# A change to a kernel

A Trainium2 kernel in raw Bass. Each change is traced through the code before it is run; then its result is given, and at the end why.

## The inputs

From the reference program:

~~~python
D_MODEL = 1024
BATCH = 1
SEQ = 256
DEPTH = 2
CHUNK = 64
N_A_LAYERS = max(1, DEPTH // 2)
N_B_LAYERS = DEPTH - N_A_LAYERS
N_HEADS = 16
HEAD_DIM = D_MODEL // N_HEADS
Q_BLOCK = 128
CONV_K = 31
N_EXPERTS = 16
N_GROUPS = 4
EXPERTS_PER_GROUP = N_EXPERTS // N_GROUPS
TOP_K = 2
D_EXPERT = D_MODEL
MOE_BLOCK = 256
ALPHA = (2.0 * DEPTH) ** 0.25
BETA = (8.0 * DEPTH) ** -0.25
LN_EPS = 1e-5
kernel_name = "yoco_conformer_fox_grouped_moe_deepnorm"
_drawn_inputs = setup_inputs
def setup_inputs(seed: int = 0) -> dict:
    key = jax.random.key(seed)
    ks = jax.random.split(key, 32)
    D, H, F, E = D_MODEL, N_HEADS, D_EXPERT, N_EXPERTS
    f32 = jnp.float32
    def nrm(i, shape, scale):
        return jax.random.normal(ks[i], shape, f32) * scale
    w_kvf = jnp.concatenate([
        nrm(20, (D, D), D ** -0.5),
        nrm(21, (D, D), BETA * D ** -0.5),
        nrm(22, (D, H), 0.1 * D ** -0.5)], axis=1)
    return {
        "x": nrm(0, (BATCH, SEQ, D), 1.0),
        "c": nrm(1, (BATCH, D), 1.0),
        "w_ada": nrm(2, (DEPTH, D, 6 * D), 0.1 * D ** -0.5),
        "b_ada": nrm(3, (DEPTH, 6 * D), 0.01),
        "ln_mix_g": 1.0 + nrm(4, (DEPTH, D), 0.02),
        "ln_mix_b": nrm(5, (DEPTH, D), 0.02),
        "ln_ffn_g": 1.0 + nrm(6, (DEPTH, D), 0.02),
        "ln_ffn_b": nrm(7, (DEPTH, D), 0.02),
        "w_pw1": nrm(8, (N_A_LAYERS, D, 2 * D), D ** -0.5),
        "b_pw1": nrm(9, (N_A_LAYERS, 2 * D), 0.01),
        "w_dw": nrm(10, (N_A_LAYERS, CONV_K, 1, D), CONV_K ** -0.5),
        "b_dw": nrm(11, (N_A_LAYERS, D), 0.01),
        "conv_ln_g": 1.0 + nrm(12, (N_A_LAYERS, D), 0.02),
        "conv_ln_b": nrm(13, (N_A_LAYERS, D), 0.02),
        "w_pw2": nrm(14, (N_A_LAYERS, D, D), BETA * D ** -0.5),
        "b_pw2": nrm(15, (N_A_LAYERS, D), 0.01),
        "w_ada_kv": nrm(16, (D, 2 * D), 0.1 * D ** -0.5),
        "b_ada_kv": nrm(17, (2 * D,), 0.01),
        "w_kvf": w_kvf,
        "b_f": 1.0 + 4.0 * jax.random.uniform(ks[23], (H,), f32),
        "w_q": nrm(24, (N_B_LAYERS, D, D), D ** -0.5),
        "w_o": nrm(25, (N_B_LAYERS, D, D), BETA * D ** -0.5),
        "router_w": nrm(26, (D, E), D ** -0.5),
        "router_b": nrm(27, (E,), 0.01),
        "w_gate": nrm(28, (DEPTH, E, D, F), D ** -0.5),
        "w_up": nrm(29, (DEPTH, E, D, F), D ** -0.5),
        "w_down": nrm(30, (DEPTH, E, F, D), BETA * F ** -0.5),
    }
def setup_inputs(seed=0):
    import zlib
    import numpy as np
    out = dict(_drawn_inputs(seed))
    spreads = {}
    factors = {'b_pw1': 3.617, 'conv_ln_g': 3.615, 'b_ada_kv': 4.046}
    for name, (base, spread) in spreads.items():
        noise = np.random.default_rng([zlib.crc32(name.encode()), seed]).standard_normal(out[name].shape)
        drawn = base * np.exp(spread * noise) if base else spread * noise
        out[name] = __import__('jax').numpy.asarray(drawn.astype(out[name].dtype))
    for name, factor in factors.items():
        out[name] = (out[name] * factor).astype(out[name].dtype)
    return out
~~~

## The kernel

This version passes the check below. Parts that the changes do not touch are left out, as marked.

~~~python
import collections
import math
from contextlib import ExitStack
import concourse.bass as bass
from concourse import mybir
F32 = mybir.dt.float32
I32 = mybir.dt.int32
ALU = mybir.AluOpType
ACT = mybir.ActivationFunctionType
AX = mybir.AxisListType
P = 128
BANK = 512
SLOTS = 32
# ... lines 14 to 17 left out
def trunk_kernel(nc, x, c, w_ada, b_ada, ln_mix_g, ln_mix_b, ln_ffn_g, ln_ffn_b,
# ... lines 19 to 21 left out
    DEPTH, E, D, F = w_gate.shape
    SEQ = x.shape[1]
    TAPS = w_dw.shape[1]
    HEADS = b_f.shape[0]
    HD = D // HEADS
    GROUPS, PER = 4, 4
    TT = SEQ // P
    KD = D // P
# ... lines 30 to 33 left out
    assert (D, F, TT, HD, E, DEPTH) == (1024, 1024, 2, 64, GROUPS * PER, 2)
    QUART = D // STRIPS
# ... lines 36 to 59 left out
    home, earlier, visit, opens = [], [], [], {}
    waiting, last_in, visits = collections.deque(range(RING)), {}, collections.Counter()
    for i in range(LOADS):
        l = next((l for l, first in enumerate((L_MOE0, L_MOE1)) if first <= i < first + 6 * E), None)
        if l is not None and i == (L_MOE0, L_MOE1)[l] + RING:
            for s in range(RING, RING + EXTRA):
                waiting.appendleft(s)
                opens[i + s - RING] = l
# ... lines 68 to 72 left out
        earlier.append(None if i in opens else last_in.get(s))
# ... lines 74 to 76 left out
    def frees(index):
        experts = sum(min(max(index + 1 - first, 0), 6 * E) for first in (L_MOE0, L_MOE1))
        of_expert = any(first <= index < first + 6 * E for first in (L_MOE0, L_MOE1))
        return of_expert, experts if of_expert else index + 1 - experts
# ... lines 81 to 98 left out
    with ctx:
        def sb(name, shape, dt=F32):
            return ctx.enter_context(nc.sbuf_tensor(name, shape, dt))
        def sem(name):
            return ctx.enter_context(nc.semaphore(name))
        def slot(index):
            return ring[:, home[index], :] if home[index] < RING else spare
# ... lines 106 to 108 left out
        work = sb("work", [P, 7168 + KD * SEQ])
        hT = work[:, 7168:7168 + KD * SEQ].rearrange("p (k t) -> p k t", k=KD)
# ... lines 111 to 116 left out
        rw = sb("rw", [P, KD, E])
# ... lines 118 to 120 left out
        ident = sb("ident", [P, P])
        before = sb("before", [P, P])
        upto = sb("upto", [P, P])
        ones = sb("ones", [P, P])
        ones_d = sb("ones_d", [P, P])
        lane = sb("lane", [P, 32])
        cmask2 = sb("cmask2", [P, 2, P])
        slots = sb("slots", [P, SLOTS])
# ... lines 129 to 146 stand in the diff
        r_s = sb("r_s", [P, TT])
        r_n = sb("r_n", [P, E])
        r_start = sb("r_start", [P, E])
        place = [sb(f"place{i}", [P, TT]) for i in range(2)]
        late = [sb(f"late{i}", [P, TT]) for i in range(2)]
        share = [sb(f"share{i}", [P, TT]) for i in range(2)]
        blocks_i = sb("blocks_i", [1, E], I32)
        at = [0]
        def part(n, **kw):
            a = work[:, at[0]:at[0] + n]
            at[0] += n
            return a.rearrange(kw["to"], **{k: v for k, v in kw.items() if k != "to"}) if kw else a
        Xg = part(QUART)
        XT = part(QUART, to="p (c s) -> p c s", c=NC)
        hh = part(QUART)
        MOST = SEQ // SLOTS
        hhT_all = part(MOST * QUART)
        hhT = part(QUART, to="p (c s) -> p c s", c=NC)
        yb = part(QUART)
        G = part(TT * SLOTS, to="p (t s) -> p t s", t=TT)
        GW = [part(TT * P, to="p (t r s) -> p t r s", t=TT, r=STRIPS) for _ in range(2)]
        GWT = part(SEQ)
        r_over = part(E * SEQ // SLOTS, to="p (e m) -> p e m", e=E)
# ... lines 170 to 177 stand in the diff
        colrows = part(D)
        brow = part(D)
        SG = part(2 * SEQ, to="p (b t) -> p b t", b=2)
        crstd = part(SEQ)
        taps4 = CV[:, KD - 1, :].rearrange("p (g k m) -> p g k m", g=4, k=KD)
        at[0] = 0
        KT = part(KD * SEQ, to="p (k t) -> p k t", k=KD)
        QT = part(KD * SEQ, to="p (k t) -> p k t", k=KD)
        V = part(TT * D, to="p (t d) -> p t d", t=TT)
        fz = part(SEQ)
        fe = part(SEQ)
        fl = part(SEQ)
        nfc = part(SEQ)
# ... lines 191 to 193 left out
        at[0] = 3 * KD * SEQ
        ltok = part(TT * HEADS, to="p (t h) -> p t h", t=TT)
        rmax, nmax, rsum, rinv = (part(2 * HEADS, to="p (i s) -> p i s", i=PAIRS) for _ in range(4))
        PRT = [hflat[:, 4 * 3 * P:5 * 3 * P], part(3 * P)]
# ... lines 198 to 200 left out
        PS = ctx.enter_context(nc.psum_tensor("PS", [P, 8, BANK], F32))
        B_GATE, B_UP, B_Y, B_M = 4, 5, 6, 7
# ... lines 203 to 210 left out
        consts = sem("consts")
# ... lines 212 to 244 left out
        cen_ready = sem("cen_ready")
        sq_ready = sem("sq_ready")
        var_done = sem("var_done")
        csd_ready = sem("csd_ready")
        cnorm_ready = sem("cnorm_ready")
        z_ready = sem("z_ready")
        y_ready = sem("y_ready")
# ... lines 252 to 257 stand in the diff
        sel_ready = sem("sel_ready")
        pos_done = sem("pos_done")
        routed = sem("routed")
        G_built = sem("G_built")
        GW_built = sem("GW_built")
        X_summed = sem("X_summed")
        X_copied = sem("X_copied")
        X_turned = sem("X_turned")
# ... lines 266 to 316 left out
                     ("conv", (1, 2), (20, 0), 6), ("u", 4), ("conv", (1, 2), (26, 6), 5),
                     ("conv", (2, 3), (11, 0), 4), ("u", 5), ("conv", (2, 3), (15, 4), 9), ("u", 6),
                     ("conv", (2, 3), (24, 13), 7), ("conv", (3, 4), (20, 0), 2), ("u", 7),
                     ("conv", (3, 4), (22, 2), 9), ("conv", (4,), (11,), 20))
        SHIFTS = 7
        def shifted(n):
            tile = hT[:, :, :].rearrange("p k t -> p (k t)")
            return tile[:, (n % SHIFTS) * SHIFTED:(n % SHIFTS + 1) * SHIFTED]
# ... lines 325 to 331 stand in the diff
        ROWS = 16 * 4
        SPREADS0 = 10
        COUNTED, WEIGHED = 4, 7
        block = ctx.enter_context(nc.Block())
        @block.sync
# ... lines 337 to 343 stand in the diff
                where = slot(index)
                if len(source.shape) == 3:
                    where = where.rearrange("p (k f) -> p k f", k=source.shape[1])
                else:
                    where = where.rearrange("p (q c f) -> p q c f", q=source.shape[1], c=NC)
                sp.dma_start(where, source).then_inc(landed[home[index]], 16)
            def load_wide(index, w):
                for j in range(ADA_G):
                    load(index + j, w[j])
            def load_pair(index, w):
                for h in range(2):
                    load(index + h, w[h])
            def load_experts(index, l):
                for e in range(E):
                    for m, w in enumerate((gate_h, up_h, down_h)):
                        for h in range(2):
                            load(index + 6 * e + 2 * m + h, w[l * E + e, h])
            sp.dma_start(cact[:, :], c.rearrange("o (p k) -> (o p) k", p=P)).then_inc(c_in, 16)
# ... lines 362 to 377 left out
        def _(pool):
# ... lines 379 to 381 left out
            pool.memset(ident[:, :], 0.0).then_inc(consts, 1)
            pool.memset(before[:, :], 1.0).then_inc(consts, 1)
            pool.memset(upto[:, :], 1.0).then_inc(consts, 1)
            pool.memset(cmask2[:, :, :], 0.0).then_inc(consts, 1)
            pool.memset(ones[:, :], 1.0).then_inc(consts, 1)
            pool.memset(ones_d[:, :], 1.0 / D).then_inc(consts, 1)
            pool.memset(plus1[:, :], 1.0).then_inc(consts, 1)
            pool.memset(eps[:, :], LN_EPS).then_inc(consts, 1)
            slots_i = hflat[:, 0:SLOTS].bitcast(I32)
            pool.iota(slots_i, [[1, SLOTS]], base=1, channel_multiplier=0).then_inc(consts, 1)
# ... lines 392 to 400 stand in the diff
            pool.affine_select(out=before[:, :], in_=before[:, :], compare_op=ALU.is_gt, fill=0.0, base=0,
                               pattern=[[1, P]], channel_multiplier=-1).then_inc(consts, 1)
            pool.affine_select(out=upto[:, :], in_=upto[:, :], compare_op=ALU.is_ge, fill=0.0, base=0,
                               pattern=[[1, P]], channel_multiplier=-1).then_inc(consts, 1)
            pool.affine_select(out=cmask2[:, 1, :], in_=cmask2[:, 1, :], compare_op=ALU.is_ge, fill=MASKED, base=0,
                               pattern=[[-1, P]], channel_multiplier=1).then_inc(consts, 1)
            pool.tensor_copy(slots[:, :], slots_i).then_inc(consts, 1)
# ... lines 408 to 413 stand in the diff
            pool.memset(plus1[0:64, 0:1], 0.0).then_inc(consts, 1)
            pool.wait_ge(consts, CONSTS - 5)
            pool.memset(plus1[64:P, 1:2], 0.0).then_inc(consts, 1)
            pool.wait_ge(consts, CONSTS - 4)
            for s in range(4):
                pool.tensor_copy(lane[32 * s:32 * s + 32, :], ident[32 * s:32 * s + 32, 32 * s:32 * s + 32]).then_inc(consts, 1)
            pool.wait_ge(consts, CONSTS)
            for h in range(2):
                pool.dma_start(rw[:, KH * h:KH * (h + 1), :],
                              router_w[HALF * h:HALF * (h + 1), :].rearrange("(p k) e -> p k e", p=P)).then_inc(router_in, 16)
            pool.dma_start(rbias[:, :], router_b.rearrange("(o e) -> o e", o=1).to_broadcast([P, E])).then_inc(router_in, 16)
# ... lines 425 to 430 left out
            for i, f in enumerate(CONV_PE):
                if i >= 2:
                    pool.wait_ge(shift_used, 4 * (i - 1))
                for q in range(4):
                    last = pool.tensor_tensor(stacks(i)[:, q], lane[:, :].unsqueeze(1).to_broadcast([P, FOURS, 32]),
                                              taps4[:, q, f, :].unsqueeze(2).to_broadcast([P, FOURS, 32]), ALU.mult)
# ... lines 437 to 454 left out
        def _(act):
# ... lines 456 to 463 left out
            for r, w in ((0, w_dw[0, :, 0, :]), (ROW_BA, b_pw1.rearrange("o (r d) -> (o r) d", r=2)), (ROW_BDW, b_dw),
                         (ROW_LNG, conv_ln_g), (ROW_LNB, conv_ln_b)):
                act.dma_start(colrows[r:r + w.shape[0], :], w).then_inc(colrows_in, 16)
# ... lines 467 to 474 left out
            def copy_hT():
                for b in (0, 2):
                    act.wait_ge(h_turned, 4 * turned[0] + b + 1)
                    act.activation(hT[:, 2 * b:2 * b + 2, :], PS[:, b, :].rearrange("p (k t) -> p k t", k=2),
                                   ACT.Copy).then_inc(hT_copied, 1)
                turned[0] += 1
            norms = [0]
            def layer_norm_root():
# ... lines 483 to 487 left out
                for t in range(TT):
# ... lines 489 to 491 left out
                        else:
                            y, dst = PS[:, 2 * t:2 * t + 2, :].rearrange("p b n -> p (b n)"), hs[:, t, :]
                    else:
                        y, dst = PS[:, 2 * t:2 * t + 2, :].rearrange("p b n -> p (b n)"), hs[:, t, :]
                    act.activation(dst, y, ACT.Copy).then_inc(y_read, 1)
                for t in range(TT):
                    act.wait_ge(ln_var, norms[0] + 1)
# ... lines 499 to 504 stand in the diff
                    act.wait_ge(X_summed, n + l)
                    act.activation(Xg, X_ps, ACT.Copy).then_inc(X_copied, 1)
                def hidden_of(n, j):
                    act.wait_ge(gate_done, n)
                    act.activation(hh, gate_ps, ACT.Silu).then_inc(sil_ready, 1)
                    take_x(n + 1)
                    act.wait_ge(hh_turned, n)
                    act.activation(hhT_all[:, bass.ds(j * QUART, QUART)], hhT_ps, ACT.Copy).then_inc(hhT_kept, 1)
                def result_of(n, j):
                    act.wait_ge(hhT_kept, n + 1)
                    act.activation(hhT.rearrange("p c s -> p (c s)"), hhT_all[:, bass.ds(j * QUART, QUART)],
                                   ACT.Copy).then_inc(hhT_copied, 1)
                    act.wait_ge(down_done, n)
                    act.activation(yb, y_ps, ACT.Copy).then_inc(yb_copied, 1)
# ... lines 519 to 539 left out
            def take_shifted(n):
# ... lines 541 to 543 left out
                act.activation(shifted(n), PS[:, 1 + n % 3, 0:SHIFTED], ACT.Copy).then_inc(shift_copied, 1)
# ... lines 545 to 560 left out
            for k in range(KD):
                act.wait_ge(cnorm_ready, k + 1)
                act.activation(hT[:, k, :], CV[:, k, :], ACT.Silu, bias=colv[:, k, ROW_LNB:ROW_LNB + 1],
# ... lines 564 to 569 left out
            for b in range(4):
                act.wait_ge(k_done, 1)
                act.activation(KT[:, 2 * b:2 * b + 2, :], PS[:, b, :].rearrange("p (k t) -> p k t", k=2),
                               ACT.Copy).then_inc(k_copied, 1)
# ... lines 574 to 578 left out
            for b in range(4):
                act.wait_ge(q_done, 1)
                act.activation(QT[:, 2 * b:2 * b + 2, :], PS[:, 4 + b, :].rearrange("p (k t) -> p k t", k=2),
                               ACT.Copy, scale=float(HD) ** -0.5).then_inc(q_copied, 1)
# ... lines 583 to 593 left out
            def take_pT(i):
# ... lines 595 to 597 left out
                act.activation(PRT[1], PS[:, 3, 0:3 * P], ACT.Copy).then_inc(pT_copied, 1)
            def take_o(i):
                act.wait_ge(o_done, i + 1)
                act.activation(hT[:, i, :], PS[:, i % 2, 0:SEQ], ACT.Copy).then_inc(o_copied, 1)
# ... lines 602 to 617 left out
        def _(pe):
            def quarter(index, k, n):
                return slot(index).rearrange("p (k f) -> p k f", k=n)[:, k, :]
            def arrived(index):
                pe.wait_ge(landed[home[index]], 16 * visit[index])
# ... lines 623 to 627 left out
            def ada_load(index, j, bank):
                arrived(index + j)
                for kk in range(2):
                    k = 2 * j + kk
                    for q in range(4):
                        last = pe.matmul(PS[32 * q:32 * q + 32, bank, :], crep[:, k, :],
                                         quarter(index + j, kk, 2)[:, q * BANK:(q + 1) * BANK],
                                         start=(k == 0), stop=(k == KD - 1), tile_position=(0, 32 * q))
                        if kk == q == 0:
# ... lines 637 to 642 left out
            def ada(index, bank):
                for j in range(ADA_G):
                    ada_load(index, j, bank)
# ... lines 646 to 665 left out
            def turn_h():
                n = hs_turned[0]
                pe.wait_ge(h_ready, 2 * n + 2)
                for b in range(4):
                    for k in (2 * b, 2 * b + 1):
                        for t in range(TT):
                            last = pe.transpose(PS[:, b, (k % 2) * SEQ + t * P:(k % 2) * SEQ + (t + 1) * P],
                                                hs[:, t, k * P:(k + 1) * P], ident[:, :])
# ... lines 674 to 676 left out
            def project(index, banks, done=None, chunk_ready=None):
                for h in range(2):
                    arrived(index + h)
                    for kk in range(KH):
                        k = KH * h + kk
                        if chunk_ready is not None:
                            pe.wait_ge(chunk_ready, k + 1)
                        for t in range(TT):
                            for q in range(2):
                                last = pe.matmul(PS[:, banks + 2 * t + q, :], hT[:, k, t * P:(t + 1) * P],
                                                 quarter(index + h, kk, KH)[:, q * BANK:(q + 1) * BANK],
# ... lines 688 to 695 left out
            def project_T(index, banks, done):
                for h in range(2):
                    arrived(index + h)
                    for kk in range(KH):
                        k = KH * h + kk
                        for f in range(KD):
                            last = pe.matmul(PS[:, banks + f // 2, (f % 2) * SEQ:(f % 2 + 1) * SEQ],
                                             quarter(index + h, kk, KH)[:, f * P:(f + 1) * P], hT[:, k, :],
                                             start=(k == 0 and f % 2 == 0), stop=(k == KD - 1),
                                             skip_group_check=True)
# ... lines 706 to 710 left out
                owed[0] = 1
            def norm_spreads(l, which, ada_index=None):
                spread_mod(modv[l], (2, 5)[which])
                if ada_index is not None:
                    pe.wait_ge(y_read, TT * (2 * l + which + 1))
                    ada(ada_index, 0)
                pe.wait_ge(rows_in[l], ROWS)
# ... lines 718 to 727 stand in the diff
                        behind(pe.matmul(PS[:, b, :], ident[0:1, 1:2].to_broadcast([1, P]), hs[0:1, 0, 0:BANK],
                                         start=True, stop=False, skip_group_check=True))
                if l > 0:
                    zero_sums()
                if l == 0:
                    for j in range(ADA_G // 2):
                        ada_load(L_ADA1_G0, j, B_Y)
                pe.wait_ge(sel_ready, l + 1)
                pe.matmul(PS[:, B_UP, 0:E], before[:, :], r_sel[:, 0, :], start=True, stop=True)
                pe.matmul(PS[:, B_UP, E:2 * E], ones[:, :], r_sel[:, 0, :], start=True, stop=False)
                pe.matmul(PS[:, B_UP, E:2 * E], before[:, :], r_sel[:, 1, :], start=False, stop=True)
                pe.matmul(PS[:, B_M, 0:E], ones[:, :], r_sel[:, 0, :], start=True, stop=False)
                pe.matmul(PS[:, B_M, 0:E], ones[:, :], r_sel[:, 1, :], start=False, stop=True).then_inc(pos_done, 1)
# ... lines 741 to 746 left out
                def sum_x(n):
                    pe.wait_ge(G_built, n + l)
                    for t in range(TT):
                        for q in range(STRIPS):
                            last = pe.matmul(X_ps[SLOTS * q:SLOTS * (q + 1), :], G[:, t, :],
                                             hs[:, t, q * QUART:(q + 1) * QUART], start=(t == 0),
                                             stop=(t == TT - 1), tile_position=(0, SLOTS * q),
                                             skip_group_check=True)
                    last.then_inc(X_summed, 1)
                def turn_x(n):
                    pe.wait_ge(X_copied, n + l)
                    for cc in range(NC):
                        last = pe.transpose(XT_ps[:, cc * P:(cc + 1) * P], Xg[:, cc * P:(cc + 1) * P], ident[:, :])
                    last.then_inc(X_turned, 1)
                def strips(load, h, rows, dst, signal):
                    arrived(load + h)
                    for kk in range(KH):
                        q, cc = divmod(KH * h + kk, NC)
                        for s in range(STRIPS):
                            last = pe.matmul(dst[SLOTS * s:SLOTS * (s + 1), :], rows[:, cc, SLOTS * q:SLOTS * (q + 1)],
                                             quarter(load + h, kk, KH)[:, QUART * s:QUART * (s + 1)],
                                             start=(h == 0 and kk == 0), stop=(h == 1 and kk == KH - 1),
                                             tile_position=(0, SLOTS * s), skip_group_check=True)
                    last.then_inc(signal, 1)
                def turn_hh(n):
                    pe.wait_ge(hh_ready, n)
                    columns = hh.rearrange("s (p c) -> s c p", c=NC)
                    for cc in range(NC):
                        last = pe.transpose(hhT_ps[:, cc * P:(cc + 1) * P], columns[:, cc, :], ident[:, :])
                    last.then_inc(hh_turned, 1)
                def turn_gw(n):
                    pe.wait_ge(GW_built, n)
                    for t in range(TT):
                        last = pe.transpose(GWT_ps[:, t * P:(t + 1) * P],
                                            GW[0][:, t, :, :].rearrange("p r s -> p (r s)"), ident[:, :])
                    last.then_inc(GW_turned, 1)
                def combine(n, closes=False):
                    pe.wait_ge(yb_copied, n)
                    pe.wait_ge(GWT_copied, n)
                    for t in range(TT):
                        for s in range(STRIPS):
                            last = pe.matmul(sums(t, s),
                                      GWT[SLOTS * s:SLOTS * (s + 1), t * P:(t + 1) * P],
                                      yb[SLOTS * s:SLOTS * (s + 1), :], start=False,
                                      stop=(closes and t == TT - 1), tile_position=(SLOTS * s, 0),
                                      skip_group_check=True)
# ... lines 793 to 815 left out
                for e in range(E):
                    blocks = pe.value_load(blocks_i[0:1, e:e + 1], min_val=1, max_val=MOST)
                    with pe.Fori(0, blocks):
                        hidden_of(pe.snap(n_pe) + 1, index + 6 * e)
                        pe.reg_add(n_pe, n_pe, 1)
                    with pe.Fori(0, blocks):
                        result_of(pe.snap(m_pe) + 1, index + 6 * e)
# ... lines 823 to 828 left out
            pe.wait_ge(consts, CONSTS)
# ... lines 830 to 833 left out
            for k in range(KD):
                last = pe.transpose(PS[:, B_Y, k * 40:k * 40 + NROWS], colrows[0:NROWS, k * P:(k + 1) * P],
                                    ident[0:NROWS, 0:NROWS])
            last.then_inc(cols_turned, 1)
            pe.wait_ge(cols_copied, 1)
            for q in range(4):
                for s in range(4):
                    of_shift = colv[:, :, s:TAPS:4]
                    last = pe.matmul(PS[32 * s:32 * s + 32, 1, 64 * q:64 * (q + 1)].rearrange("p (k m) -> p k m", k=KD)[:, :, 0:of_shift.shape[2]],
                                     ident[:, 32 * q:32 * q + 32], of_shift, start=True, stop=True,
                                     tile_position=(0, 32 * s), skip_group_check=True)
# ... lines 845 to 852 left out
            for f in range(KD):
                for g in range(2):
                    for j in range(4):
                        if f == g == 0:
                            arrived(L_PW1 + j)
                        for kk in range(2):
                            k = 2 * j + kk
                            last = pe.matmul(PS[:, f, g * SEQ:(g + 1) * SEQ],
                                             quarter(L_PW1 + j, kk, 2)[:, g * D + f * P:g * D + (f + 1) * P],
                                             hT[:, k, :], start=(k == 0), stop=(k == KD - 1), skip_group_check=True)
                            if f == KD - 1 and g == 1 and kk == 1 and j < 3:
# ... lines 864 to 868 left out
            def shift_u(i):
                f = CONV_PE[i]
                pe.wait_ge(u_ready, f + 1)
                for q in range(4):
# ... lines 873 to 875 left out
                    for s in range(4):
                        last = pe.matmul(PS[32 * s:32 * s + 32, 1 + n % 3, 0:SHIFTED], ident[:, 32 * q:32 * q + 32],
                                         U[:, f, s:s + SHIFTED], start=True, stop=True, tile_position=(0, 32 * s),
                                         skip_group_check=True)
                    last.then_inc(u_shifted, 1)
            def conv_fours(i):
# ... lines 882 to 884 left out
                for m in range(FOURS):
                    for q in range(4):
                        last = pe.matmul(PS[32 * q:32 * q + 32, f, 0:SEQ], stacks(i)[:, q, m, :],
                                         shifted(4 * i + q)[:, 4 * m:4 * m + SEQ], start=(m == 0), stop=(m == FOURS - 1),
                                         tile_position=(0, 32 * q), skip_group_check=True)
# ... lines 890 to 936 left out
            for k in range(KD):
                last = pe.matmul(PS[0:HEADS, 0, 0:SEQ], wf[:, k, :], hT[:, k, :], start=(k == 0), stop=(k == KD - 1))
# ... lines 939 to 946 left out
            for t in range(TT):
                last = pe.transpose(PS[:, 0, t * HEADS:(t + 1) * HEADS], fl[0:HEADS, t * P:(t + 1) * P],
                                    ident[0:HEADS, 0:HEADS])
# ... lines 950 to 953 left out
            for r in (0, HD):
                pe.matmul(PS[r:r + HEADS, 2, 0:P], ltok[:, 0, :], upto[:, :], start=True, stop=True,
                          tile_position=(0, r), skip_group_check=True)
                pe.matmul(PS[r:r + HEADS, 2, P:2 * P], ltok[:, 0, :], ones[:, :], start=True, stop=False,
                          tile_position=(0, r), skip_group_check=True)
                last = pe.matmul(PS[r:r + HEADS, 2, P:2 * P], ltok[:, 1, :], upto[:, :], start=False, stop=True,
                                 tile_position=(0, r), skip_group_check=True)
# ... lines 961 to 963 left out
            def scores(i):
                if i >= 2:
                    pe.wait_ge(exp_done, i - 1)
                for t in range(TT):
                    o, n = (0, P)[t], (t + 1) * P
                    for r in range(2):
                        h = slice(HD * r, HD * r + HD)
                        pe.matmul(PS[:, 4 + 2 * (i % 2) + r, o:o + n], QT[h, i, t * P:(t + 1) * P], KT[h, i, 0:n],
                                  start=True, stop=False, tile_position=(HD * r, 0), skip_group_check=True)
                    for r in range(2):
                        h = slice(HD * r, HD * r + HD)
                        one = HD * r + 2 * i + r
                        last = pe.matmul(PS[:, 4 + 2 * (i % 2) + r, o:o + n], ident[h, one:one + 1].to_broadcast([HD, P]),
                                         nfc[h, 0:n], start=False, stop=True, tile_position=(HD * r, 0),
                                         skip_group_check=True)
                last.then_inc(s_done, 1)
            def turn_probs(i):
# ... lines 981 to 983 left out
                for r in range(2):
                    for n in range(3):
                        last = pe.matmul(PS[:, 2 + r, n * P:(n + 1) * P], PR[:, i % 2, r, n * P:(n + 1) * P],
                                         diagonal(i, 2 * r + (0, 1, 1)[n]), start=True, stop=True, skip_group_check=True)
                last.then_inc(p_turned, 1)
            def weigh(i):
# ... lines 990 to 992 left out
                for n in range(3):
                    t, k = (0, 1, 1)[n], (0, 0, 1)[n]
                    for r in range(2):
                        h = 2 * i + r
                        last = pe.matmul(PS[HD * r:HD * r + HD, i % 2, t * P:(t + 1) * P], V[:, k, h * HD:(h + 1) * HD],
                                         PRT[r][:, n * P:(n + 1) * P], start=(n != 2), stop=(n != 1),
                                         tile_position=(0, HD * r), skip_group_check=True)
# ... lines 1000 to 1017 left out
        def _(dve):
            chain = [0]
            def link(ins):
                chain[0] += 1
                ins.then_inc(dchain, 1)
                dve.wait_ge(dchain, chain[0])
            turned, adas, spreads, norms, ys = [0], [0], [0], [0], [0]
            def copy_hT():
                for b in (1, 3):
                    dve.wait_ge(h_turned, 4 * turned[0] + b + 1)
                    dve.tensor_copy(hT[:, 2 * b:2 * b + 2, :],
                                    PS[:, b, :].rearrange("p (k t) -> p k t", k=2)).then_inc(hT_copied, 1)
                turned[0] += 1
            def add_ada(tile, g, bank):
                adas[0] += 1
                dve.wait_ge(ada_done, adas[0])
                dve.scalar_tensor_tensor(out=tile[:, g, :], in0=tile[:, g, :], scalar=plus1[:, g:g + 1],
                                         in1=PS[:, bank, :], op0=ALU.add, op1=ALU.add).then_inc(ada_added, 1)
# ... lines 1036 to 1051 left out
            def modulate():
# ... lines 1053 to 1057 left out
                for t in range(TT):
                    last = dve.tensor_tensor(chunks(t), by_chunk(xs[:, t, :]), by_chunk(row), ALU.mult)
# ... lines 1060 to 1062 left out
                for t in range(TT):
                    dve.tensor_tensor(chunks(t), chunks(t), by_chunk(row), ALU.add).then_inc(h_ready, 1)
# ... lines 1065 to 1068 left out
            def close_sublayer(ada_next=None, done=None):
                ys[0] += 1
                row = spread_banks()
                for t in range(TT):
                    dve.wait_ge(y_read, 2 * (ys[0] - 1) + t + 1)
                    last = dve.tensor_tensor(hs[:, t, :], hs[:, t, :], row, ALU.mult)
                last.then_inc(spread_used, 1)
                dve.wait_ge(spread_used, spreads[0])
                for t in range(TT):
                    last = dve.scalar_tensor_tensor(out=xs[:, t, :], in0=xs[:, t, :], scalar=ALPHA, in1=hs[:, t, :],
                                                    op0=ALU.mult, op1=ALU.add)
                link(last)
# ... lines 1081 to 1083 left out
                link(last)
                for t in range(TT):
                    dve.bn_aggr(mv[:, t, :], stats[:, t, :, :].rearrange("p q s -> p (q s)")).then_inc(ln_var, 1)
                norms[0] += 2
                dve.wait_ge(ln_sd, norms[0])
                link(dve.reciprocal(rstd[:, :], rstd[:, :]))
                for t in range(TT):
                    last = dve.tensor_scalar(xs[:, t, :], xs[:, t, :], mv[:, t, 0:1], rstd[:, t:t + 1],
                                             ALU.subtract, ALU.mult)
                link(last)
                if ada_next is not None:
# ... lines 1095 to 1107 stand in the diff
                dve.tensor_tensor(r_ex[:, :, :], r_p[:, :, :], r_s[:, :].unsqueeze(2).to_broadcast([P, TT, E]),
                                  ALU.subtract).then_inc(lmax_ready, 1)
                dve.wait_ge(lexp_ready, l + 1)
                link(dve.tensor_reduce(r_s[:, :], r_ex[:, :, :], AX.X, ALU.add))
                link(dve.reciprocal(r_s[:, :], r_s[:, :]))
                link(dve.tensor_tensor(r_p[:, :, :], r_ex[:, :, :], r_s[:, :].unsqueeze(2).to_broadcast([P, TT, E]), ALU.mult))
# ... lines 1114 to 1126 stand in the diff
                link(dve.tensor_tensor(wg, wg, gb, ALU.mult))
                link(dve.tensor_reduce(r_s[:, :], r_w[:, :, :], AX.X, ALU.add))
                link(dve.reciprocal(r_s[:, :], r_s[:, :]))
                link(dve.tensor_tensor(r_wn[:, :, 0:E], r_w[:, :, :], r_s[:, :].unsqueeze(2).to_broadcast([P, TT, E]), ALU.mult))
                dve.memset(GWT, 0.0).then_inc(none_pending, 1)
                if l == 0:
                    dve.memset(yb, 0.0).then_inc(none_pending, 1)
                dve.wait_ge(none_pending, 2 + l)
# ... lines 1135 to 1140 left out
                link(dve.tensor_tensor(r_over[:, :, :], PS[:, B_M, 0:E].unsqueeze(2).to_broadcast([P, E, SEQ // SLOTS]),
                                       limits[:, :].unsqueeze(1).to_broadcast([P, E, SEQ // SLOTS]), ALU.is_gt))
                link(dve.tensor_reduce(r_n[:, :], r_over[:, :, :], AX.X, ALU.add))
                dve.tensor_copy(blocks_i[:, :], r_n[0:1, :]).then_inc(counted, 1)
                link(dve.tensor_tensor(r_before[:, :, :], ahead[:, :, :],
                                       r_n[:, :].unsqueeze(1).to_broadcast([P, E, E]), ALU.mult))
                link(dve.tensor_reduce(r_start[:, :], r_before[:, :, :], AX.X, ALU.add))
                link(dve.scalar_tensor_tensor(out=r_pos[:, :, :],
                                              in0=PS[:, B_UP, 0:TT * E].rearrange("p (t e) -> p t e", t=TT), scalar=1.0,
                                              in1=r_start[:, :].unsqueeze(1).to_broadcast([P, TT, E]),
                                              op0=ALU.add, op1=ALU.add))
                link(dve.tensor_tensor(r_pos[:, :, :], r_pos[:, :, :], r_sel[:, :, :], ALU.mult))
                dve.tensor_reduce(place[0][:, :], r_pos[:, :, :], AX.X, ALU.max).then_inc(counted, 1)
                dve.tensor_reduce(place[1][:, :], r_pos[:, :, :], AX.X, ALU.add).then_inc(counted, 1)
                dve.wait_ge(counted, COUNTED * l + 3)
                dve.tensor_tensor(place[1][:, :], place[1][:, :], place[0][:, :], ALU.subtract).then_inc(counted, 1)
                dve.wait_ge(counted, COUNTED * (l + 1))
                dve.sem_inc(routed, 1)
                def build_G(n):
# ... lines 1160 to 1163 left out
                    for t in range(TT):
                        last = dve.scalar_tensor_tensor(out=G[:, t, :], in0=slots[:, :], scalar=place[1][:, t:t + 1],
                                                        in1=G[:, t, :], op0=ALU.is_equal, op1=ALU.add)
                    last.then_inc(G_built, 1)
                def build_GW(n):
                    every = slots[:, :].unsqueeze(1).to_broadcast([P, STRIPS, SLOTS])
                    for i in range(2):
                        for t in range(TT):
                            last = dve.tensor_scalar(GW[i][:, t, :, :], every, late[i][:, t:t + 1], share[i][:, t:t + 1],
                                                     ALU.is_equal, ALU.mult)
                    last.then_inc(GW_begun, 1)
                    dve.wait_ge(GW_begun, n)
                    dve.tensor_tensor(GW[0], GW[0], GW[1], ALU.add).then_inc(GW_built, 1)
# ... lines 1177 to 1179 left out
                def hidden_of(n):
                    for i in range(2):
                        last = dve.tensor_scalar(place[i][:, :], place[i][:, :], float(SLOTS), None, ALU.subtract)
# ... lines 1183 to 1187 left out
                    dve.tensor_tensor(hh, hh, up_ps, ALU.mult).then_inc(hh_ready, 1)
                    take_xT(n + 1)
                def result_of(n):
                    build_GW(n)
                    for i in range(2):
                        last = dve.tensor_scalar(late[i][:, :], late[i][:, :], float(SLOTS), None, ALU.subtract)
# ... lines 1194 to 1201 left out
                dve.tensor_tensor(r_hit[:, :, :], r_pos[:, :, :],
                                  place[0][:, :].unsqueeze(2).to_broadcast([P, TT, E]), ALU.is_equal).then_inc(weighed, 1)
                dve.wait_ge(weighed, WEIGHED * l + 1)
                dve.tensor_tensor(r_hit[:, :, :], r_hit[:, :, :], r_wn[:, :, :], ALU.mult).then_inc(weighed, 1)
                dve.wait_ge(weighed, WEIGHED * l + 2)
                dve.tensor_reduce(share[0][:, :], r_hit[:, :, :], AX.X, ALU.add).then_inc(weighed, 1)
                dve.tensor_tensor(r_wn[:, :, :], r_wn[:, :, :], r_hit[:, :, :], ALU.subtract).then_inc(weighed, 1)
                dve.wait_ge(weighed, WEIGHED * l + 4)
                dve.tensor_reduce(share[1][:, :], r_wn[:, :, :], AX.X, ALU.add).then_inc(weighed, 1)
# ... lines 1211 to 1227 left out
            link(dve.memset(U[:, :, PAD + SEQ:PAD + SEQ + 1], 0.0))
            dve.wait_ge(consts, CONSTS)
            dve.wait_ge(c_acted, 1)
            dve.tensor_copy(crep[:, :, :], cact[:, :].unsqueeze(2).to_broadcast([P, KD, 32])).then_inc(c_spread, 1)
# ... lines 1232 to 1245 left out
            for step, f, *taps in DVE_STEPS:
                if step == "u":
                    dve.wait_ge(sig_ready, f + 1)
                    dve.scalar_tensor_tensor(out=U[:, f, PAD:PAD + SEQ], in0=PS[:, f, 0:SEQ],
                                             scalar=colv[:, f, ROW_BA:ROW_BA + 1], in1=SG[:, f % 2, :],
                                             op0=ALU.add, op1=ALU.mult).then_inc(u_ready, 1)
# ... lines 1252 to 1254 left out
                for i in range(count):
                    for fc, j0 in zip(f, first):
                        j = j0 + i
                        if j == 0:
                            dve.wait_ge(u_ready, fc + 1)
                            ins = dve.tensor_scalar(CV[:, fc, :], U[:, fc, 0:SEQ], colv[:, fc, 0:1],
                                                    colv[:, fc, ROW_BDW:ROW_BDW + 1], ALU.mult, ALU.add)
                        else:
                            dve.wait_ge(dchain, tap_done[fc])
                            ins = dve.scalar_tensor_tensor(out=CV[:, fc, :], in0=U[:, fc, j:j + SEQ],
                                                           scalar=colv[:, fc, j:j + 1], in1=CV[:, fc, :],
                                                           op0=ALU.mult, op1=ALU.add)
# ... lines 1267 to 1277 left out
            for k in range(KD):
                dve.tensor_tensor(CV[:, k, :], CV[:, k, :], PS[:, 4, 0:SEQ], ALU.subtract).then_inc(cen_ready, 1)
            dve.wait_ge(cen_ready, KD)
            dve.wait_ge(csd_ready, 1)
            link(dve.reciprocal(crstd, crstd))
            for k in range(KD):
                dve.tensor_tensor(CV[:, k, :], CV[:, k, :], crstd, ALU.mult).then_inc(cnorm_ready, 1)
# ... lines 1285 to 1298 left out
            link(dve.tensor_scalar(fz[0:HEADS, :], PS[0:HEADS, 0, 0:SEQ], bf[:, 0:1], None, ALU.add))
            link(dve.tensor_scalar(fe[0:HEADS, :], fz[0:HEADS, :], -1.0, None, ALU.mult))
            dve.tensor_tensor(fe[0:HEADS, :], fe[0:HEADS, :], fz[0:HEADS, :], ALU.max).then_inc(fz_ready, 1)
            dve.wait_ge(fln_ready, 1)
            dve.scalar_tensor_tensor(out=fl[0:HEADS, :], in0=fz[0:HEADS, :], scalar=0.0, in1=fe[0:HEADS, :],
                                     op0=ALU.min, op1=ALU.subtract).then_inc(logf_ready, 1)
# ... lines 1305 to 1310 left out
            for r in (0, HD):
                last = dve.tensor_scalar(nfc[r:r + HEADS, :], PS[r:r + HEADS, 2, 0:SEQ], -1.0, None, ALU.mult)
            last.then_inc(fcum_copied, 1)
            def row_max(i):
                dve.wait_ge(s_done, i + 1)
                for r in range(2):
                    for t in range(TT):
                        where = PS[:, 4 + 2 * (i % 2) + r, (0, P)[t]:(P, 3 * P)[t]]
                        mask = cmask2[:, 1 - t:2, :].rearrange("p b n -> p (b n)")
                        last = dve.tensor_tensor_reduce(out=where, in0=where, in1=mask, scale=1.0, scalar=MASKED,
                                                        op0=ALU.add, op1=ALU.max, accum_out=rmax[:, i, 2 * r + t:2 * r + t + 1])
                link(last)
                dve.tensor_scalar(nmax[:, i, :], rmax[:, i, :], -1.0, None, ALU.mult).then_inc(nmax_ready, 1)
# ... lines 1324 to 1349 left out
def kernel(**inputs):
# ... lines 1351 to 1360 left out
    shape = arrays["in_x_dram"].shape
# ... lines 1362 to 1365 left out
~~~

## The check

Each version is built for the chip and then run in the instruction-level simulator with its race detector on. The run must end, and the outputs must be finite and agree with the reference within bounds. A version can fail by a data race, a semaphore race, a deadlock, NaN or inf, wrong values, a read of memory that it has not written, or a refusal by the build. The simulator fills memory that was never written with NaN and refuses most reads of bytes that still belong to an earlier tile.

## Change 1, to the kernel above

~~~diff
--- before.py
+++ after.py
@@ -129,18 +129,16 @@
         limits = sb("limits", [P, SEQ // SLOTS])
         ahead = sb("ahead", [P, E, E])
         plus1 = sb("plus1", [P, 3])
-        later = sb("later", [P, 2 * GROUPS, PER])
+        lower = sb("lower", [P, PER, PER])
         eps = sb("eps", [P, 1])
         stats = sb("stats", [P, TT, 2, 6])
         mv = sb("mv", [P, TT, 2])
         rstd = sb("rstd", [P, TT])
         r_ex = sb("r_ex", [P, TT, E])
         r_p = sb("r_p", [P, TT, E])
-        r_c = sb("r_c", [P, 2 * GROUPS, PER])
         r_rk = sb("r_rk", [P, 2 * GROUPS, PER])
         r_sel = sb("r_sel", [P, TT, E])
         r_gs = sb("r_gs", [P, TT, GROUPS])
-        r_gc = sb("r_gc", [P, TT, GROUPS])
         r_gr = sb("r_gr", [P, TT, GROUPS])
         r_w = sb("r_w", [P, TT, E])
         r_wn = sb("r_wn", [P, TT, E])
@@ -170,8 +168,11 @@
         r_before = part(E * E, to="p (e f) -> p e f", e=E)
         r_hit = part(TT * E, to="p (t e) -> p t e", t=TT)
         r_pos = part(TT * E, to="p (t e) -> p t e", t=TT)
+        r_ge = part(2 * GROUPS * PER * PER, to="p (r i j) -> p r i j", i=PER, j=PER)
+        r_gt = part(2 * GROUPS * PER * PER, to="p (r i j) -> p r i j", i=PER, j=PER)
         assert at[0] <= 7168 + KD * SEQ - EXTRA * KH * D
         spare = work[:, 7168 + KD * SEQ - KH * D:7168 + KD * SEQ]
+        parts = work[:, 0:2 * SEQ].rearrange("p (b t) -> p b t", b=2)
         at[0] = 0
         U = part(KD * (SEQ + PAD + 1), to="p (k t) -> p k t", k=KD)
         CV = part(KD * SEQ, to="p (k t) -> p k t", k=KD)
@@ -252,6 +253,9 @@
         y_read = sem("y_read")
         ln_var = sem("ln_var")
         ln_sd = sem("ln_sd")
+        logits_parted = sem("logits_parted")
+        parts_copied = sem("parts_copied")
+        parts_kept = sem("parts_kept")
         logits_done = sem("logits_done")
         lmax_ready = sem("lmax_ready")
         lexp_ready = sem("lexp_ready")
@@ -325,7 +329,7 @@
         def stacks(i):
             tile = hs[:, :, :].rearrange("p t d -> p (t d)")
             return tile[:, (i % 2) * D:(i % 2 + 1) * D].rearrange("p (g m c) -> p g m c", g=4, c=32)
-        CONSTS = 26
+        CONSTS = 27
         COLROWS = 16 * 5
         LATER = 16 * 9
         ROUTER = 16 * 6
@@ -337,7 +341,7 @@
         def _(sp):
             def load(index, source):
                 if index in opens:
-                    sp.wait_ge(logits_done, opens[index] + 1)
+                    sp.wait_ge(logits_parted, 2 * opens[index] + 2)
                 elif earlier[index] is not None:
                     of_expert, count = frees(earlier[index])
                     sp.wait_ge(expert_free if of_expert else half_free, count)
@@ -392,9 +396,7 @@
             limits_i = hflat[:, SLOTS:SLOTS + SEQ // SLOTS].bitcast(I32)
             pool.iota(limits_i, [[SLOTS, SEQ // SLOTS]], base=0, channel_multiplier=0).then_inc(consts, 1)
             pool.memset(ahead[:, :, :], float(SLOTS)).then_inc(consts, 1)
-            for v in range(PER):
-                last = pool.memset(later[:, :, v:v + 1], float(PER - 1 - v))
-            last.then_inc(consts, 1)
+            pool.memset(lower[:, :, :], 1.0).then_inc(consts, 1)
             pool.wait_ge(consts, 12)
             pool.affine_select(out=ident[:, :], in_=ident[:, :], compare_op=ALU.not_equal, fill=1.0, base=0,
                                pattern=[[1, P]], channel_multiplier=-1).then_inc(consts, 1)
@@ -408,6 +410,8 @@
             pool.tensor_copy(limits[:, :], limits_i).then_inc(consts, 1)
             pool.affine_select(out=ahead[:, :, :], in_=ahead[:, :, :], compare_op=ALU.is_gt, fill=0.0, base=0,
                                pattern=[[1, E], [-1, E]], channel_multiplier=0).then_inc(consts, 1)
+            pool.affine_select(out=lower[:, :, :], in_=lower[:, :, :], compare_op=ALU.is_gt, fill=0.0, base=0,
+                               pattern=[[1, PER], [-1, PER]], channel_multiplier=0).then_inc(consts, 1)
             pool.wait_ge(consts, CONSTS - 7)
             pool.memset(limits[:, 0:1], -1.0).then_inc(consts, 1)
             pool.wait_ge(consts, CONSTS - 6)
@@ -499,6 +503,8 @@
                     act.activation(rstd[:, t:t + 1], mv[:, t, 1:2], ACT.Sqrt, bias=eps[:, 0:1]).then_inc(ln_sd, 1)
                     norms[0] += 1
             def moe(l):
+                act.wait_ge(logits_parted, 2 * l + 1)
+                act.activation(parts[:, 0, :], PS[:, B_GATE, 0:SEQ], ACT.Copy).then_inc(parts_kept, 1)
                 act.wait_ge(lmax_ready, l + 1)
                 act.activation(r_ex[:, :, :], r_ex[:, :, :], ACT.Exp).then_inc(lexp_ready, 1)
                 def take_x(n):
@@ -718,10 +724,19 @@
                 spread_ln(2 * which)
                 spread_ln(2 * which + 1)
             def moe(index, l):
+                for kk in range(2):
+                    for q in range(4):
+                        last = pe.matmul(PS[32 * q:32 * q + 32, (B_GATE, B_M)[kk], 0:SEQ],
+                                         rw[:, 2 * q:2 * q + 2, :].rearrange("p k e -> p (k e)"), hT[:, 2 * q + kk, :],
+                                         start=True, stop=True, tile_position=(0, 32 * q), skip_group_check=True)
+                    last.then_inc(logits_parted, 1)
+                pe.wait_ge(parts_kept, l + 1)
+                pe.wait_ge(parts_copied, l + 1)
                 for t in range(TT):
-                    for k in range(KD):
-                        last = pe.matmul(PS[:, B_GATE, t * E:(t + 1) * E], hT[:, k, t * P:(t + 1) * P],
-                                         rw[:, k, :], start=(k == 0), stop=(k == KD - 1))
+                    for kk in range(2):
+                        last = pe.matmul(PS[:, B_UP, 2 * E + t * E:2 * E + (t + 1) * E],
+                                         parts[:, kk, t * P:(t + 1) * P], lane[:, kk * E:(kk + 1) * E],
+                                         start=(kk == 0), stop=(kk == 1))
                 last.then_inc(logits_done, 1)
                 def zero_sums():
                     for b in range(4):
@@ -1095,13 +1110,20 @@
                     add_ada(*ada_next, 0)
                 with_row(xs, xs, ALU.mult)
                 with_row(xs, xs, ALU.add, done)
-            def ranks(rank, compared, values, n):
-                for d in range(1, n):
-                    link(dve.tensor_tensor(compared[:, :, 0:n - d], values[:, :, 0:n - d], values[:, :, d:n], ALU.is_ge))
-                    link(dve.tensor_tensor(rank[:, :, d:n], rank[:, :, d:n], compared[:, :, 0:n - d], ALU.add))
-                    link(dve.tensor_tensor(rank[:, :, 0:n - d], rank[:, :, 0:n - d], compared[:, :, 0:n - d], ALU.subtract))
+            def ranks(rank, values, rows):
+                n = values.shape[-1]
+                mine = values.unsqueeze(3).to_broadcast([P, rows, n, n])
+                others = values.unsqueeze(2).to_broadcast([P, rows, n, n])
+                dve.tensor_tensor(r_gt[:, 0:rows], others, mine, ALU.is_gt)
+                link(dve.tensor_tensor(r_ge[:, 0:rows], others, mine, ALU.is_ge))
+                link(dve.tensor_tensor(r_ge[:, 0:rows], r_ge[:, 0:rows],
+                                       lower[:, :, :].unsqueeze(1).to_broadcast([P, rows, n, n]), ALU.mult))
+                link(dve.tensor_tensor(r_ge[:, 0:rows], r_ge[:, 0:rows], r_gt[:, 0:rows], ALU.max))
+                link(dve.tensor_reduce(rank, r_ge[:, 0:rows], AX.X, ALU.add))
             def moe(l):
-                lg = PS[:, B_GATE, 0:TT * E].rearrange("p (t e) -> p t e", t=TT)
+                lg = PS[:, B_UP, 2 * E:2 * E + TT * E].rearrange("p (t e) -> p t e", t=TT)
+                dve.wait_ge(logits_parted, 2 * l + 2)
+                dve.tensor_copy(parts[:, 1, :], PS[:, B_M, 0:SEQ]).then_inc(parts_copied, 1)
                 dve.wait_ge(logits_done, l + 1)
                 link(dve.tensor_tensor(r_p[:, :, :], lg, rbias[:, :].unsqueeze(1).to_broadcast([P, TT, E]), ALU.add))
                 link(dve.tensor_reduce(r_s[:, :], r_p[:, :, :], AX.X, ALU.max))
@@ -1114,13 +1136,11 @@
                 pg = r_p[:, :, :].rearrange("p t (g i) -> p (t g) i", g=GROUPS)
                 selg = r_sel[:, :, :].rearrange("p t (g i) -> p (t g) i", g=GROUPS)
                 wg = r_w[:, :, :].rearrange("p t (g i) -> p (t g) i", g=GROUPS)
-                link(dve.tensor_copy(r_rk[:, :, :], later[:, :, :]))
-                ranks(r_rk, r_c, pg, PER)
+                ranks(r_rk[:, :, :], pg, 2 * GROUPS)
                 link(dve.tensor_scalar(selg, r_rk[:, :, :], 2.0, None, ALU.is_lt))
                 link(dve.tensor_tensor(wg, pg, selg, ALU.mult))
                 link(dve.tensor_reduce(r_gs[:, :, :].rearrange("p t g -> p (t g)"), wg, AX.X, ALU.add))
-                link(dve.tensor_copy(r_gr[:, :, :], later[:, 0:TT, :]))
-                ranks(r_gr, r_gc, r_gs, GROUPS)
+                ranks(r_gr[:, :, :], r_gs[:, :, :], TT)
                 link(dve.tensor_scalar(r_gs[:, :, :], r_gr[:, :, :], 1.0, None, ALU.is_lt))
                 gb = r_gs[:, :, :].rearrange("p t g -> p (t g)").unsqueeze(2).to_broadcast([P, 2 * GROUPS, PER])
                 dve.tensor_tensor(selg, selg, gb, ALU.mult).then_inc(sel_ready, 1)
~~~

### Trace

1. Hunks in order.
- Tiles: `later`, `r_c`, `r_gc` go; `lower` [P,4,4] comes.
- `work`: `r_ge`, `r_gt` (128 columns each) follow `r_pos`; `parts` is `work[:, 0:512]`.
- Semaphores `logits_parted`, `parts_copied`, `parts_kept` are new.
- `CONSTS` 26 to 27.
- SP: `opens` loads wait `logits_parted >= 2l+2` instead of `logits_done`.
- Pool: `lower` memset replaces the `later` memsets; one `affine_select` added.
- ACT `moe`: copies bank 4 to `parts[:,0]`.
- PE `moe`: eight matmuls into banks 4 and 7, then four into bank 5, columns 32:64.
- DVE: new `ranks`; `lg` moves to bank 5; bank 7 is copied to `parts[:,1]`.

2. `consts`. Before the wait for 12: eight memsets, two iotas, `ahead`, `lower` = 12. The middle block has ident, before, upto, cmask2, slots, limits, ahead, lower = 8, total 20 = 27-7. Limits gives 21 (CONSTS-6), the two `plus1` memsets 22 and 23, four `lane` copies 27. Every threshold is met exactly, and the wait for 12 separates the `lower` memset from its select.

3. Logit arithmetic. lhsT is `rw[:, 2q:2q+2, :]`, [128,32]. Row 32q+16j+e of bank (4,7)[kk] holds rw[:,2q+j,e]·hT[:,2q+kk,t]. The wanted rows have j = kk. `lane[p,c]` is 1 where p%32 = c, so `lane[:, kk*16:(kk+1)*16]` picks rows 32q+16kk+e for all q. Stage two sums q = 0..3 and kk = 0,1, covering k = 0..7, with the same pairing of `rw[:,k]` and `hT[:,k]` as before. All 128 partitions × 256 columns of both banks are written, so the copies read no unwritten PSUM.

4. PSUM flags. Stage one is single matmuls, one quadrant each, column tiles of the same rows. In stage two, t=0 starts and stops at columns 32:48 before t=1 starts at 48:64. The Trainium skill, "PSUM — Partial Sum Buffer", states that matmuls start and complete in program order and that a start clears bits, not data; it warns against two groups open in one bank, and these are sequential. The t=0 logits survive.

5. Do two engines meet in a bank? ACT reads bank 4 at `logits_parted >= 2l+1` while PE writes bank 7; DVE reads bank 7 at 2l+2 (values 2, then 4). PE writes bank 5 after `parts_kept` and `parts_copied`. DVE reads `lg` after `logits_done`; the next PE writes to bank 5 (columns 0:32) and bank 7 follow `pe.wait_ge(sel_ready, l + 1)`, which DVE raises behind the linked read of `lg` and after its bank 7 copy, already awaited through `parts_copied`. `zero_sums` uses banks 0 to 3 and `ada_load` bank 6. Later gate matmuls into bank 4 follow `parts_kept`.

6. Earlier readers of banks 5 and 7. Bank 4 was written at this point already; banks 7 and 5 are now written earlier. PE reaches `moe` after `turn_h`, which waits `h_ready`, raised by DVE's `modulate` after the spread rows were consumed. The bodies of `spread_mod` and `spread_banks`, and the `hT_copied` wait, are left out. No printed line puts a pending reader in either bank.

7. `parts` aliasing. Columns 0:512 are `Xg` and `XT` in the expert phase (QUART 256), `U` in the conv, `KT` in attention. Readers of `U` and `KT` precede the sublayer result, hence `h_ready`, hence `logits_parted`, which both writers wait for. Later, ACT's `take_x` overwrites `Xg` after `X_summed`, raised by PE matmuls issued after the stage-two reads. `XT` follows `X_turned` by name; the body of `take_xT` is left out. The prefetch `take_x(n + 1)` at the end of layer 0 precedes the layer-1 attention chain.

8. SP wait. `spare` overlays the upper part of `hT`. The last reader of `hT` is now stage one, whose final matmul raises `logits_parted` to 2 (l=0) or 4 (l=1), matching `2 * opens[index] + 2`. That it extends below `hT` depends on size: HALF·D per load gives KH = 4, so `spare` is 4096 columns, `work[5120:9216]`. This covers `hT` (7168:9216) and 5120:7168.

9. Space. With EXTRA = 1 the bound is 9216-4096 = 5120. STRIPS = 4 follows from tile positions of 32. Sum: Xg, XT, hh 768; hhT_all 2048 (2816); hhT, yb 512 (3328); G 64 (3392); GW 2×256 (3904); GWT 256 (4160); r_over 128 (4288); r_before 256 (4544); r_hit, r_pos 64 (4608); r_ge, r_gt 256 (4864). 4864 <= 5120, so the assert holds and neither tile touches `spare`. EXTRA's definition is left out; 2 would give 1024, which the passing code already exceeds. The earlier release of the load opens no overlap with `parts` or `lane`.

10. `r_ge`/`r_gt` at 4608:4864 alias `CV` or `V`, whose readers finish before `logits_done`, by the chain in step 7. Both are fully written over `0:rows` before being read.

11. Rank values. `mine[i,j] = v[i]`, `others[i,j] = v[j]`. The pattern `[[1,4],[-1,4]]` with `is_gt` keeps 1 where i-j > 0. Rank is the count of j with v[j] > v[i], or v[j] >= v[i] and j < i. The old code counted j<i with v[j] >= v[i], plus j>i with v[j] > v[i]: identical. Shapes: [P,8,4,4] reduced to `r_rk` [P,8,4]; [P,2,4,4] to `r_gr` [P,2,4]. Three free dims, with SBUF inputs both starting at partition 0.

12. The unlinked `r_gt` write. It has no `then_inc`. Is its reader, the `ALU.max` instruction, ordered? The Trainium skill, "VectorE: DVE Perf Modes", warns that a read directly after a write on DVE is stale without a semaphore, and states that a semaphore or one intervening DVE op removes it. Here two instructions intervene, each followed by a `dchain` wait on its completion. Its neighbours conflict with nothing: the next instruction writes `r_ge` and reads the same sources. `pg` comes from the linked `r_p` multiply, `r_gs` from the linked reduce. The second call overwrites `r_gt` after the linked max has read it.

13. DVE `parts` copy: `parts_copied` has one incrementer per layer, as has `parts_kept`. `logits_parted` is raised only by PE, in order. No cycle: ACT and DVE wait on PE's stage one, which waits on neither of the new semaphores. The removed linked copies guarded only `r_rk` and `r_gr` seeds, which are now written outright by linked reduces.

14. Weighing. Counts and values close on printed lines; space and bank hand-offs rest partly on left-out ones. The riskiest new access is the read of the unlinked `r_gt` write; `link(dve.tensor_tensor(r_ge[:, 0:rows], others, mine, ALU.is_ge))` and the following link close it. Second is the earlier write to banks 7 and 5, whose prior readers are partly left out. The forecast is a pass.

Verdict before the run: it passes the check (chance of passing: 77 in 100).

### Result

The version passed the check.

## Why change 1 passed

A near version failed with a data race:

~~~text
PsumBankConflict: PSUM bank conflict (core 0): PE WRITE(PS) and the earlier PE WRITE(PS) both use PSUM bank 5, partitions 0-31, and nothing orders them: the earlier instruction is PE instruction #531 and engine PE is only synchronized with PE instructions through #530. PSUM collision: two Tensor Engine matmuls from different row tiles (stationary operands at SBUF partitions 0 and 32, tiling mode 32x128) write the same PSUM bank quadrant (partitions 0-127 and 0-127) without ordering. The PE array runs different row tiles of one tiling mode concurrently; on trn2 this is NRT error 1004 (PSUM_COLLISION) at 4 or more fp32 columns per matmul and silently wrong sums at 1-2 columns.
[cut]
~~~

From that version to this one (the hunks that bear on the fault; 3 others are left out):

~~~diff
--- before.py
+++ after.py
@@ -502,4 +504,6 @@
                     norms[0] += 1
             def moe(l):
+                act.wait_ge(logits_parted, 2 * l + 1)
+                act.activation(parts[:, 0, :], PS[:, B_GATE, 0:SEQ], ACT.Copy).then_inc(parts_kept, 1)
                 act.wait_ge(lmax_ready, l + 1)
                 act.activation(r_ex[:, :, :], r_ex[:, :, :], ACT.Exp).then_inc(lexp_ready, 1)
@@ -723,14 +727,15 @@
                 for kk in range(2):
                     for q in range(4):
-                        last = pe.matmul(PS[32 * q:32 * q + E, B_GATE, 0:SEQ], rw[:, 2 * q + kk, :], hT[:, 2 * q + kk, :],
-                                         start=(kk == 0), stop=(kk == 1), tile_position=(0, 32 * q),
-                                         skip_group_check=True)
-                last.then_inc(logits_parted, 1)
+                        last = pe.matmul(PS[32 * q:32 * q + 32, (B_GATE, B_M)[kk], 0:SEQ],
+                                         rw[:, 2 * q:2 * q + 2, :].rearrange("p k e -> p (k e)"), hT[:, 2 * q + kk, :],
+                                         start=True, stop=True, tile_position=(0, 32 * q), skip_group_check=True)
+                    last.then_inc(logits_parted, 1)
+                pe.wait_ge(parts_kept, l + 1)
                 pe.wait_ge(parts_copied, l + 1)
                 for t in range(TT):
-                    for q in range(4):
-                        r = slice(32 * q, 32 * q + E)
-                        last = pe.matmul(PS[:, B_UP, 2 * E + t * E:2 * E + (t + 1) * E], Xg[r, t * P:(t + 1) * P], ident[r, r],
-                                         start=(q == 0), stop=(q == 3), tile_position=(32 * q, 0), skip_group_check=True)
+                    for kk in range(2):
+                        last = pe.matmul(PS[:, B_UP, 2 * E + t * E:2 * E + (t + 1) * E],
+                                         parts[:, kk, t * P:(t + 1) * P], lane[:, kk * E:(kk + 1) * E],
+                                         start=(kk == 0), stop=(kk == 1))
                 last.then_inc(logits_done, 1)
                 def zero_sums():
@@ -1118,8 +1123,6 @@
             def moe(l):
                 lg = PS[:, B_UP, 2 * E:2 * E + TT * E].rearrange("p (t e) -> p t e", t=TT)
-                dve.wait_ge(logits_parted, l + 1)
-                for q in range(4):
-                    last = dve.tensor_copy(Xg[32 * q:32 * q + E, :], PS[32 * q:32 * q + E, B_GATE, 0:SEQ])
-                last.then_inc(parts_copied, 1)
+                dve.wait_ge(logits_parted, 2 * l + 2)
+                dve.tensor_copy(parts[:, 1, :], PS[:, B_M, 0:SEQ]).then_inc(parts_copied, 1)
                 dve.wait_ge(logits_done, l + 1)
                 link(dve.tensor_tensor(r_p[:, :, :], lg, rbias[:, :].unsqueeze(1).to_broadcast([P, TT, E]), ALU.add))
~~~

The second-stage sum into `B_UP` (bank 5) was the easiest place to break.

The near version added the four partial logits with `Xg[r, ...]` as stationary operand and `tile_position=(32 * q, 0)`: four row tiles writing the same 16 columns of bank 5. The message names stationary operands at partitions 0 and 32, likely q = 0 and q = 1, with #531 the earlier. Its rule is that different row tiles of one tiling mode run concurrently and, without ordering, collide in one bank quadrant. The Trainium skill, "PSUM — Partial Sum Buffer", agrees and gives error 1004 from 4 fp32 columns per matmul; 16 exceeds that (not run on a chip).

This version contracts over all 128 partitions: `parts[:, kk, t * P:(t + 1) * P]` against `lane[:, kk * E:(kk + 1) * E]`, with no `tile_position`. The selector sums over q inside one matmul, so no two row tiles meet.

Stage one uses only column tiles, `(0, 32 * q)`, on disjoint quadrants, which that page allows. The widened operand `rw[:, 2 * q:2 * q + 2, :]` fills 32 rows per quadrant, so the whole-partition copies into `parts` read written PSUM.

The unchanged `scores` also uses row tiles, but gives each `r` its own bank. The simulator pass settles nothing about the chip.

The trace in hindsight. Steps 3 to 5 decided it. Step 4 cleared stage two on program order and start flags alone; it never tested row tiles, the hazard the near run shows. Step 14 ranked the unlinked `r_gt` write as riskiest instead.

Step 10 is false: "alias `CV` or `V`". `V` (4096:6144) is right. `PAD` is left out, but the 31 causal taps imply 30, so `U` takes 2296 columns, `CV` ends at 4344, and 4608:4864 lies in `colrows` (4344:5368).

Step 8 opens with a false sentence, "overlays the upper part of `hT`": `spare` (5120:9216) covers all of `hT`, as the step's own last sentence says.

Steps 6 and 7 rested on left-out lines; steps 8 and 9 inferred KH, STRIPS and EXTRA. The pass settles these and the `r_gt` ordering for the simulator only.

To carry over. When a change adds matmuls that sum partial results held on different partition strips, check whether operands of different row tiles of one tiling mode write one PSUM bank quadrant without ordering; program order on TensorE does not separate them. Column tiles on disjoint quadrants and a single full-partition contraction do not raise this conflict.
